# A change to a kernel

A Trainium2 kernel in raw Bass. Each change is traced through the code before it is run; then its result is given, and at the end why.

## The inputs

From the reference program:

~~~python
D_MODEL = 1024
BATCH = 1
SEQ = 1024
DEPTH = 2
GRID_W = 64
CTX_LEN = 256
N_MIXERS = 2
MIXER_MLA = 0
MIXER_CONV = 1
N_HEADS = 8
QK_NOPE = 128
QK_ROPE = 64
V_HEAD = 128
Q_LORA = 256
KV_LORA = 128
CONV_W = 3
D_FF = ((8 * D_MODEL + 3 * 256 - 1) // (3 * 256)) * 256
ROPE_THETA = 10000.0
NORM_EPS = 1e-6
Q_BLOCK = 128
ATTN_SCALE = 1.0 / math.sqrt(QK_NOPE + QK_ROPE)
N_MLA_LAYERS = (DEPTH + N_MIXERS - 1) // N_MIXERS
N_CONV_LAYERS = DEPTH // N_MIXERS
kernel_name = "hybrid_mla_shortconv_dit_block"
_drawn_inputs = setup_inputs
def setup_inputs(seed: int = 0) -> dict:
    key = jax.random.key(seed)
    ks = jax.random.split(key, 24)
    f32 = jnp.float32
    def nrm(k, shape, scale):
        return jax.random.normal(k, shape, f32) * scale
    def gain(k, shape):
        return 1.0 + 0.02 * jax.random.normal(k, shape, f32)
    d = D_MODEL
    return {
        "x": nrm(ks[0], (BATCH, SEQ, d), 1.0),
        "c": nrm(ks[1], (BATCH, d), 1.0),
        "ctx": nrm(ks[2], (BATCH, CTX_LEN, d), 1.0),
        "c_ctx": nrm(ks[3], (d,), 1.0),
        "ada_w": nrm(ks[4], (DEPTH, d, 6 * d), 0.5 * d ** -0.5),
        "ada_b": nrm(ks[5], (DEPTH, 6 * d), 0.02),
        "norm_mix": gain(ks[6], (DEPTH, d)),
        "norm_ffn": gain(ks[7], (DEPTH, d)),
        "mla_w_dq": nrm(ks[8], (N_MLA_LAYERS, d, Q_LORA), d ** -0.5),
        "mla_q_norm": gain(ks[9], (N_MLA_LAYERS, Q_LORA)),
        "mla_w_uq": nrm(ks[10], (N_MLA_LAYERS, Q_LORA, N_HEADS * (QK_NOPE + QK_ROPE)), Q_LORA ** -0.5),
        "mla_w_dkv": nrm(ks[11], (N_MLA_LAYERS, d, KV_LORA + QK_ROPE), d ** -0.5),
        "mla_kv_norm": gain(ks[12], (N_MLA_LAYERS, KV_LORA)),
        "mla_w_ukv": nrm(ks[13], (N_MLA_LAYERS, KV_LORA, N_HEADS * (QK_NOPE + V_HEAD)), KV_LORA ** -0.5),
        "mla_w_o": nrm(ks[14], (N_MLA_LAYERS, N_HEADS * V_HEAD, d), (N_HEADS * V_HEAD) ** -0.5),
        "conv_w_in": nrm(ks[15], (N_CONV_LAYERS, d, 3 * d), d ** -0.5),
        "conv_w": nrm(ks[16], (N_CONV_LAYERS, CONV_W, d), CONV_W ** -0.5),
        "conv_w_out": nrm(ks[17], (N_CONV_LAYERS, d, d), d ** -0.5),
        "ffn_w_gate": nrm(ks[18], (DEPTH, d, D_FF), d ** -0.5),
        "ffn_w_up": nrm(ks[19], (DEPTH, d, D_FF), d ** -0.5),
        "ffn_w_down": nrm(ks[20], (DEPTH, D_FF, d), D_FF ** -0.5),
        "final_norm": gain(ks[21], (d,)),
    }
def setup_inputs(seed=0):
    import zlib
    import numpy as np
    out = dict(_drawn_inputs(seed))
    spreads = {}
    factors = {'ctx': 6.91,
     'norm_mix': 4.946,
     'norm_ffn': 6.331,
     'mla_q_norm': 8.0,
     'mla_kv_norm': 8.0,
     'final_norm': 2.752}
    for name, (base, spread) in spreads.items():
        noise = np.random.default_rng([zlib.crc32(name.encode()), seed]).standard_normal(out[name].shape)
        drawn = base * np.exp(spread * noise) if base else spread * noise
        out[name] = __import__('jax').numpy.asarray(drawn.astype(out[name].dtype))
    for name, factor in factors.items():
        out[name] = (out[name] * factor).astype(out[name].dtype)
    return out
~~~

## The kernel

This version passes the check below. Parts that the changes do not touch are left out, as marked.

~~~python
from collections import defaultdict
from contextlib import ExitStack
import numpy as np
import concourse.bass as bass
from concourse import mybir
F32 = mybir.dt.float32
F32R = mybir.dt.float32r
ALU = mybir.AluOpType
ACT = mybir.ActivationFunctionType
AX_X = mybir.AxisListType.X
P = 128
D = 1024
# ... lines 13 to 15 left out
KD = D // P
# ... lines 17 to 23 left out
CONV_BLOCKS = D // (2 * P)
# ... lines 25 to 29 left out
N_PE_MOD = 2 * KD
N_ATT_MOD = 4 * KD
PRO_TILES = 4
W_KV, W_KR, W_Q0, W_Q1 = range(PRO_TILES)
MASK16 = [(p + 16) % 32 for p in range(32)]
COND = 32
SEL_BANK = (4, 5)
# ... lines 37 to 41 left out
    def add(self, name, k=1):
        self.n[name] += k
    def at(self, name, back=0):
# ... lines 45 to 66 left out
        group = gb + 2 if k >= 6 else gb + 1
# ... lines 68 to 76 left out
        group, at = (gb, k + 2) if k + 2 < KT else (gb + 1, k + 2 - KT)
# ... lines 78 to 135 left out
AFTER = [(mod_col(0, SHIFT2), 2), (mod_col(1, SHIFT1), 3), (mod_col(1, SHIFT2), 4)]
GATES = [mod_col(0, GATE1), mod_col(0, GATE2), mod_col(1, GATE1), mod_col(1, GATE2)]
A, B = 0, 1
def wo_at(n):
    return PRO_TILES + (0, 1, 2, 3, 4, 5, 8, 9)[n]
def f0_at(n):
    return PRO_TILES + (n + 6 if n < 2 else n + 8)
CONV_AT = PRO_TILES + 8 + 6 * FFN_BLOCKS
# ... lines 144 to 156 left out
        out.extend(((phase, blk, name, f), at, slot) for name, f, at, slot in tiles)
# ... lines 158 to 241 left out
def build(nc, x_t, ctx_t, cc, c_row, ada_pe, ada_rows, vec, consts, rope, head_w, stream, out_t):
    ctx = ExitStack()
# ... lines 244 to 249 left out
    ident = sb("ident", [P], F32, 0)
    ones = sb("ones", [P], F32, 512)
    mods = sb("mods", [96], F32, 1024)
    vecs = sb("vecs", [163], F32, 1408)
    ctx_mod = sb("ctx_mod", [16], F32, 2080)
    svec = sb("svec", [5, KD], F32, 2144)
    sel = sb("sel", [2], F32, 2336)
# ... lines 257 to 266 left out
    bias_sb = sb("bias_sb", [PRO_TILES, 2], F32, 2720)
# ... lines 268 to 285 left out
    ada_ring = sb("ada_ring", [8, D], F32, K0)
    rx = [sb("rxa", [HT], F32, K0 + 34816), sb("rxc", [TC], F32, K0 + 32768), sb("rxb", [HT], F32, H0 + 32768)]
    A0 = K0 + 45056
    pw = sb("pw", [PRO_TILES, D], F32, A0)
    sw_hi = sb("sw_hi", [PRO_TILES, D], F32R, A0 + 16384)
    sw_lo = sb("sw_lo", [PRO_TILES, D], F32R, A0 + 32768)
    cw_hi, cw_lo = sb("cw_hi", [2, D], F32R, A0 + 49152), sb("cw_lo", [2, D], F32R, A0 + 57344)
# ... lines 293 to 295 left out
    ada_row = sb("ada_row", [D], F32, R0 + 4096)
# ... lines 297 to 309 left out
    cond = sb("cond", [KD, COND], F32, X0 + 11264)
    one_col = sb("one_col", [COND], F32, X0 + 12288)
# ... lines 312 to 367 left out
        tile, part = {"A11": (0, 0), "S3": (0, 0), "A12": (0, 1), "S4": (0, 1), "A21": (1, 0), "S1": (1, 0),
                      "A22": (1, 1)}[name]
        return rq[:, 2 * mat + tile, part * HT:(part + 1) * HT]
    ps = ctx.enter_context(nc.psum_tensor("ps", [P, 8, 512], F32))
    flat = ps[:].rearrange("p b n -> p (b n)")
    def sem(name):
        return ctx.enter_context(nc.semaphore("s_" + name))
    in_small, in_ctx, in_tab, in_row = (sem(n) for n in ("in_small", "in_ctx", "in_tab", "in_row"))
    in_x = [sem(f"in_x{k}") for k in range(KD)]
    in_xh = [[sem(f"in_x{half}{n}") for n in range(2)] for half in "ab"]
    in_ada = [sem(f"in_ada{k}") for k in range(8)]
    in_raw = [sem("in_raw0"), sem("in_raw1")]
    in_pw = [sem(f"in_pw{n}") for n in range(PRO_TILES)]
    x_top, sw_top, sw_low, shift_set, bias_mm, kv_t, q_t, q_first = (
        sem(n) for n in "x_top sw_top sw_low shift_set bias_mm kv_t q_t q_first".split())
    ada_row_a, ada_row_v, ada_sel, bias_row_set, bias_sel, bias_set, x_sq, sq_mm, sq_row = (
        sem(n) for n in "ada_row_a ada_row_v ada_sel bias_row_set bias_sel bias_set x_sq sq_mm sq_row".split())
    in_mod = [sem("in_mod0"), sem("in_mod1")]
    in_head, out_done = sem("in_head"), sem("out_done")
    in_modf = sem("in_modf")
    const_set, silu_done, ada_mm, mod_set, mod_p, mod_c, mod_out, mod_used, sv_set = (
        sem(n) for n in "const_set silu_done ada_mm mod_set mod_p mod_c mod_out mod_used sv_set".split())
    sqd, sqa, st_sum, st_sd, st_dg, st_bc, st_rs, n_lo = (
        sem(n) for n in "sqd sqa st_sum st_sd st_dg st_bc st_rs n_lo".split())
    t_hi, t_lo, pj, dn, xe = (sem(n) for n in ("t_hi", "t_lo", "pj", "dn", "xe"))
    kv_sq, q_sq, kr_t, kr_sh, kr_rot, kv_done, kr_done, q_done, tok_t, tok_h, tok_done = (
        sem(n) for n in "kv_sq q_sq kr_t kr_sh kr_rot kv_done kr_done q_done tok_t tok_h tok_done".split())
    hw_h, hw_l, uv_h, uv_l, rg, ra, rd, s_mm, mx, ex, ri, pv, ol_r, ol_l, q_sh, q_rot, q_ready = (
        sem(n) for n in "hw_h hw_l uv_h uv_l rg ra rd s_mm mx ex ri pv ol_r ol_l q_sh q_rot q_ready".split())
    o_h, sil, gm, cs, zm, gl, fin = (sem(n) for n in ("o_h", "sil", "gm", "cs", "zm", "gl", "fin"))
    v = sem("v")
    wait_end = sem("wait_end")
    in_q = [sem(f"in_q{n}") for n in range(4)]
    in_dn = [sem("in_dn0"), sem("in_dn1")]
    op_h, op_l, op_sum, prod = sem("op_h"), sem("op_l"), sem("op_sum"), sem("prod")
    b_sum, b_h, b_l, b_set = sem("b_sum"), sem("b_h"), sem("b_l"), sem("b_set")
# ... lines 404 to 410 stand in the diff
    sq_end, fin_a, fin_p = sem("sq_end"), sem("fin_a"), sem("fin_p")
    sq_last = [tmp[0], tmp[1], ab[0], ab[1]]
    HALF = (slice(0, HT), slice(HT, T))
    ALL = slice(None)
    def acc_of(j):
        if j == J_XB:
            return rstd[0]
        if j in (J_MIX + 2, J_MIX + 6):
            return acc_a
        return acc[1 if j in (J_CTX, J_KVC, J_KVB, J_QB) else 0] if j < J_MIX else acc[j % 2]
    def sq_of(j, n):
        return (sq_a if j in (J_MIX + 2, J_MIX + 6) else sq)[n % 2]
    def rstd_of(j):
        if j <= J_XB:
            return rx[j]
        return rstd[1 if j in (J_KVC, J_KVB, J_QB) else 0] if j < J_MIX else rstd[j % 2]
    def squares_home(j, k):
        if j == J_CTX:
            return sq4[k % 4][:, TC * (k // 4):TC * (k // 4 + 1)]
        return sq4[k % 4][:]
    SOURCES = {"a": (x0[0], x0_hi[0], x0_lo[0], HT, 0), "ctx": (ctx_sb, ctx_hi, ctx_lo, TC, KD),
               "b": (x0[1], x0_hi[1], x0_lo[1], HT, 2 * KD)}
    def k_cols(t, first, end, k):
        return t[:, first:end, k * P:(k + 1) * P]
    def scaled(n, of):
        return (sw_hi[:, n, :], sw_lo[:, n, :]) if of == "lat" else (cw_hi[:, n, :], cw_lo[:, n, :])
    def bias_of(tile, of):
        return bias_sb[:, tile, of:of + 1]
# ... lines 439 to 461 left out
        return 3 * KD + 2 * KD * turn + KD * half + k + 1
    def cols_of(t, n, width):
        return t[:, n:n + width] if isinstance(n, int) else t[:, bass.ds(n, width)]
    block = ctx.enter_context(nc.Block())
    @block.sync
    def _(sp):
        C = Counts()
        def tile_in(n, k):
            if C.n["t_lo"] >= 2:
                sp.wait_ge(t_lo, C.at("t_lo", 1))
            sp.dma_start(raw[k][:], tile_of(stream, n)).then_inc(in_raw[k], 16)
            C.add("t_lo")
        def ada_in(group, n):
            if group:
                sp.wait_ge(ada_mm, n // 4 + 1)
            sp.dma_start(ada_ring[:, n, :], ada_pe[KD * (1 - group) + n]).then_inc(in_ada[n], 16)
        def x_half_in(half):
            for n in range(2):
                ks = slice(4 * n, 4 * n + 4)
                sp.dma_start(x0[half][:, ks, :], x_view[:, ks, HALF[half]]).then_inc(in_xh[half][n], 16)
        sp.dma_start(ident[:], consts[:, 0:P]).then_inc(in_small, 16)
        sp.dma_start(cc_sb[:].rearrange("p k j -> p (k j)"), cc).then_inc(in_small, 16)
        sp.dma_start(ones[:], consts[:, P:2 * P]).then_inc(in_small, 16)
        sp.dma_start(vecs[:], vec).then_inc(in_small, 16)
        x_view = x_t.rearrange("(k p) t -> p k t", p=P)
# ... lines 487 to 493 stand in the diff
            ada_in(1, n)
        x_half_in(1)
        sp.dma_start(tab[:].rearrange("p a t -> p (a t)"), rope).then_inc(in_tab, 16)
        def head_in(n):
            sp.wait_ge(uv_l, C.at("uv_l"))
            sp.dma_start(hraw[:], tile_of(head_w, n)).then_inc(in_head, 16)
            C.add("uv_l")
        def mod_in(n, k):
            sp.wait_ge(mod_p, C.at("mod_p", 1))
            sp.dma_start(mod_raw[:, k, :], tile_of(ada_rows, n)).then_inc(in_mod[k], 16)
            C.add("mod_p")
        sp.wait_ge(pj, 4)
        sp.dma_start(hraw[:], head_w[0]).then_inc(in_head, 16)
        C.add("uv_l")
        sp.wait_ge(pj, 6)
        sp.dma_start(row_a[:], c_row.partition_broadcast(P)).then_inc(in_row, 16)
        for k in range(2):
            sp.dma_start(mod_raw[:, k, :], ada_rows[k]).then_inc(in_mod[k], 16)
        C.add("mod_p", 2)
        head_in(1)
        with sp.Fori(0, PASSES) as i:
            C.enter(i, {"uv_l": 2, "mod_p": 8})
            for j in range(2):
                head_in(i * 2 + (2 + j))
                for k in range(4):
# ... lines 519 to 522 left out
        def stream_in(first, end):
            for n in range(first, end):
# ... lines 525 to 610 left out
    def _(pe):
# ... lines 612 to 632 left out
                    last = nc.tensor.matmul(ps[:, bank, t:t + 1], part[:, t * P:(t + 1) * P], ones[:, 0:1],
                                            start=n == 0, stop=n == len(parts) - 1)
            last.then_inc(st_sum, 1)
        def square_rounds(j, bank, first, end):
            for k in range(first, end):
                pe.wait_ge(x_sq, KD * j + k + 1)
                at = COND * (k % 4)
                nc.tensor.matmul(ps[at:at + COND, bank, 0:job_cols(j)], one_col[:], squares_home(j, k),
                                 start=k < 4, stop=k >= 4).then_inc(sq_mm, 1)
        def job_bcast(j):
            pe.wait_ge(st_dg, j + 1)
            if j >= 1:
                pe.wait_ge(st_rs, j)
            for t in range(job_cols(j) // P):
                last = nc.tensor.matmul(ps[:, job_banks(j)[1], t * P:(t + 1) * P], ones[:], diag[:, t, :],
                                        start=True, stop=True)
            last.then_inc(st_bc, 1)
        def ada_rounds(group, bank):
            for part in range(2):
                ada_round(group, part, bank)
        def ada_round(group, part, bank):
            for n in range(4 * part, 4 * part + 4):
                pe.wait_ge(in_ada[n], 16 * (group + 1))
            for k in range(KD):
                j = k % 4
# ... lines 658 to 663 stand in the diff
            for m in range(KD):
                last = nc.tensor.matmul(ps[:, SEL_BANK[group], 2 * m:2 * m + 2], ada_row[:, m * P:(m + 1) * P], sel[:],
                                        start=True, stop=True)
            last.then_inc(ada_sel, 1)
        def bias_rounds(bank):
            pe.wait_ge(shift_set, 1)
            for k in range(KD):
                j = k % 4
                last = nc.tensor.matmul(ps[COND * j:COND * (j + 1), bank, :], cond[:, k, :],
                                        k_cols(pw, 0, PRO_TILES, k), start=k < 4, stop=k >= 4)
            last.then_inc(bias_mm, 1)
        def bias_select():
            pe.wait_ge(bias_row_set, 1)
            for n in range(PRO_TILES):
                last = nc.tensor.matmul(ps[:, SEL_BANK[1], 2 * n:2 * n + 2],
                                        bias_row[:, n * P:(n + 1) * P], sel[:], start=True, stop=True)
            last.then_inc(bias_sel, 1)
        def project(tile, bank, of, hooks=()):
            _, hi, lo, cols, first = SOURCES[of]
# ... lines 683 to 689 stand in the diff
                for at, what, *args in hooks:
                    if at == k and k < KD - 1:
                        what(*args)
            last.then_inc(pj, 1)
            for at, what, *args in hooks:
                if at == KD - 1:
                    what(*args)
# ... lines 697 to 707 stand in the diff
        job_sum(J_CTX)
        project(W_KV, 2, "ctx")
        pe.wait_ge(q_t, 2)
        project(W_KR, 3, "ctx", ((0, ada_select, 1), (1, square_rounds, J_XB, 1, 0, 4), (5, job_bcast, J_CTX)))
        project(W_KV, 0, "a", ((0, bias_rounds, 4), (4, square_rounds, J_XB, 1, 4, KD), (KD - 1, bias_select)))
        pe.wait_ge(sq_row, J_XB + 1)
        project(W_KR, 1, "a", ((0, job_sum, J_XB), (3, job_bcast, J_XB), (5, job_sum, J_QA)))
        def tiles_ready(phase, blk, name, f):
            if phase == "conv" and blk == 0 and name != "out":
                pe.wait_ge(cv_l, CONV_FIRST.index((name, f)) + 1)
                return
            pe.wait_ge(t_lo, TILE_N[phase, blk, name, f] + 1)
        kinds = []
        def ring(kind):
            if len(kinds) >= 2:
                if kinds[-2] in SPLIT_KINDS:
                    pe.wait_ge(rd, C.at("rd", int(kinds[-1] in SPLIT_KINDS)))
                else:
                    pe.wait_ge(ra, C.at("ra", 1))
            kinds.append(kind)
            C.add("ra")
            if kind in SPLIT_KINDS:
                C.add("rd")
            return 5 + (len(kinds) - 1) % 2
        def scores_part(group, n):
# ... lines 733 to 776 left out
        def out_part(d, m):
# ... lines 778 to 785 left out
            low = wo_lo if pair_n == 0 else w_lo
            for f in range(4):
# ... lines 788 to 792 left out
                last = nc.tensor.matmul(out, low[w], hi, start=False, stop=f == 3)
# ... lines 794 to 799 left out
        def item(kind, gb, k, last_pass=False):
            if kind == "S":
                return scores_part(gb, k)
            if kind == "T":
# ... lines 804 to 806 left out
                for j in range(4):
                    last = nc.tensor.transpose(ps[:, bank, j * P:(j + 1) * P],
                                               pbuf[:, 4 * (gb % 2) + j, k * P:(k + 1) * P], ident[:])
# ... lines 810 to 846 left out
        project(W_KV, 2, "b", ((1, job_bcast, J_QA), (2, job_sum, J_KVC), (5, job_bcast, J_KVC)))
        pe.wait_ge(kr_t, 1)
        project(W_KR, 3, "b", ((0, job_sum, J_KVA), (3, job_bcast, J_KVA)))
# ... lines 850 to 854 left out
        project(W_Q0, 3, "b", ((4, job_bcast, J_KVB),))
        project(W_Q1, 4, "b")
# ... lines 857 to 860 left out
        for b in TOK_ORDER:
            for t in range(min(4, KT - 4 * b)):
                last = nc.tensor.transpose(ps[:, 5 + b, t * P:(t + 1) * P],
                                           kvf[:, (4 * b + t) * P:(4 * b + t + 1) * P], ident[:])
# ... lines 865 to 1030 left out
        def conv(turn, job_b, job_a):
            for blk in range(CONV_BLOCKS):
                first, end = blk == 0, blk == CONV_BLOCKS - 1
                for e, (name, half, f) in enumerate(CONV_E):
                    tiles_ready("conv", blk, name, f)
                    if e >= 4 or not first:
# ... lines 1037 to 1044 left out
                    for k in range(KD):
# ... lines 1046 to 1048 left out
                        if first and e == 3 and k == 1:
                            job_sum(job_b)
                        if first and e == 4 and k == 1:
# ... lines 1052 to 1057 left out
                down_late(D_CONV + 2 * blk + 1, GL_CONV + 4 * blk + 3, job_a if end else None,
                          job_a if end else None)
# ... lines 1060 to 1088 left out
        for bank in (4, 5):
# ... lines 1090 to 1093 left out
    def _(act):
# ... lines 1095 to 1105 left out
            nc.scalar.activation(dst, src, ACT.Square).then_inc(sqd, 1)
        def job_sqrt(j):
            n = job_cols(j) // P
            act.wait_ge(st_sum, j + 1)
            if j >= 1:
                act.wait_ge(st_dg, j)
            nc.scalar.activation(sd[:, 0:n], ps[:, job_banks(j)[0], 0:n], ACT.Sqrt, bias=eps_c[:, 0:1],
                                 scale=1.0 / job_n(j)).then_inc(st_sd, 1)
        def job_out(j):
            act.wait_ge(st_bc, j + 1)
            copy(rstd_of(j)[:, 0:job_cols(j)], ps[:, job_banks(j)[1], 0:job_cols(j)]).then_inc(st_rs, 1)
        def tile_hi(dst, k, *free):
            C.add(f"in_raw{k}", 16)
            act.wait_ge(in_raw[k], C.at(f"in_raw{k}"))
            for sem_value in free:
                act.wait_ge(*sem_value)
            copy(dst, raw[k][:]).then_inc(t_hi, 1)
        def squares_tops(j, of, first=0, end=KD):
            full, hi, _, cols, _ = SOURCES[of]
            for k in range(first, end):
                n = KD * j + k
                act.wait_ge(in_ctx if of == "ctx" else in_xh["ab".index(of)][k // 4], 16)
                if k >= 4 and j != J_CTX:
                    act.wait_ge(sq_mm, n - 3)
                nc.scalar.activation(squares_home(j, k), full[:, k, :], ACT.Square).then_inc(x_sq, 1)
                copy(hi[:, k, :], full[:, k, :]).then_inc(x_top, 1)
# ... lines 1132 to 1146 stand in the diff
            act.wait_ge(st_sum, {J_KVC: J_CTX, J_KVA: J_QA, J_KVB: J_KVC}[j] + 1)
            nc.scalar.activation(acc_of(j)[:, 0:job_cols(j)], kvf[:, at:at + job_cols(j)], ACT.Square,
                                 bias=bias_of(W_KV, of), scale=1.0).then_inc(kv_sq, 1)
        def q_squares(j):
            act.wait_ge(q_t, 2 if j == J_QA else 4)
            act.wait_ge(st_sum, (J_XA if j == J_QA else J_KVB) + 1)
            nc.scalar.activation(acc_of(j)[:], tmp[0][:], ACT.Square, bias=bias_of(W_Q0, 0), scale=1.0)\
                .then_inc(q_sq, 1)
            nc.scalar.activation(sq[0][:], tmp[1][:], ACT.Square, bias=bias_of(W_Q1, 0), scale=1.0).then_inc(q_sq, 1)
        entries = [0]
        def ring_out(kind, k, gb, par, group_n):
            bank = 5 + entries[0] % 2
            entries[0] += 1
            C.add("rg")
            act.wait_ge(rg, C.at("rg"))
            if kind == "W":
                copy(wa_hi[:].rearrange("p k n -> p (k n)"), ps[:, bank, 0:QK * P]).then_inc(ra, 1)
            elif kind == "Q":
                copy(qa[par][0][:, HALF[k]], ps[:, bank, :]).then_inc(ra, 1)
            elif kind == "R":
                if k == 0 and (C.i is not None or C.n["q_ready"]):
                    act.wait_ge(q_ready, C.at("q_ready"))
                if k == 0:
                    C.add("q_ready")
                copy(qsb[k][:], ps[:, bank, :]).then_inc(ra, 1)
# ... lines 1172 to 1180 left out
        def top(phase, blk, name, f, *free):
# ... lines 1182 to 1185 left out
        def prepare(what, n, half=None):
            if what == "wo":
                top("out", 0, "wo", n, (q_ready, HEADS))
# ... lines 1189 to 1200 left out
            nc.scalar.activation(pbuf[:, buf, :], flat[:, TK * (j % 2):TK * (j % 2 + 1)], ACT.Exp,
                                 bias=nmax[:, j % 2:j % 2 + 1], scale=SCALE, accum_out=rsum[:, buf:buf + 1])\
                .then_inc(ex, 1)
        def item(kind, gb, k, group_n=0):
            if kind == "X":
                exp_tile(gb, k)
            elif kind in RING_KINDS:
                ring_out(kind, k, gb, head_parity(gb), group_n)
            elif kind == "HW":
                head_hi()
            elif kind == "UV":
                value_hi(head_parity(gb))
        def group(gb, last_pass, group_n):
            for kind, turn, k in group_script(gb, last_pass):
                item(kind, turn, k, group_n)
                if kind == "PV":
                    if last_pass and (gb, k) in PREP:
                        prepare(*PREP[gb, k])
        def mods_to_place(i):
            C.add("mod_p", 8)
            act.wait_ge(mod_p, C.at("mod_p"))
            copy(cols_of(mods, i * 8 + N_PE_MOD, 8), mod_new[:]).then_inc(mod_out, 1)
            C.add("mod_out")
        act.wait_ge(in_small, 64)
        act.wait_ge(const_set, 1)
# ... lines 1226 to 1237 stand in the diff
        job_sqrt(J_CTX)
        squares_tops(J_XB, "b", 4, KD)
        job_out(J_CTX)
        act.wait_ge(bias_mm, 1)
        copy(bias_row[:], ps[:, 4, :]).then_inc(bias_row_set, 1)
        square_row(J_XB, 1)
        item("HW", -3, 0)
        item("UV", -3, 0)
        act.wait_ge(bias_set, 1)
        job_sqrt(J_XB)
        q_squares(J_QA)
        kv_squares(J_KVC, T, 1, 1)
        job_out(J_XB)
        job_sqrt(J_QA)
        kv_squares(J_KVA, 0, 2, 0)
        item("W", -3, 0)
        job_out(J_QA)
        job_sqrt(J_KVC)
        job_out(J_KVC)
        job_sqrt(J_KVA)
        kv_squares(J_KVB, HT, 3, 0)
        act.wait_ge(q_done, 2)
        job_out(J_KVA)
        item("R", -3, 0)
        job_sqrt(J_KVB)
# ... lines 1263 to 1267 left out
        nc.scalar.activation(warm, eps_c[:, 0:1], ACT.Sqrt).then_inc(warmed, 1)
        for at, b in enumerate(TOK_ORDER):
# ... lines 1270 to 1274 left out
        for entry in FIRST_ITEMS:
            item(*entry)
            if entry == QUERY_B_SUM:
                job_sqrt(J_QB)
                act.wait_ge(warmed, 1)
                nc.scalar.activation(warm, eps_c[:, 0:1], ACT.Exp).then_inc(warmed, 1)
# ... lines 1281 to 1297 left out
        def h_top_of(turn, half, k):
            shift, _ = AFTER[turn]
            act.wait_ge(h_mul, KD * (2 * turn + half) + k + 1)
            nc.scalar.activation(h[0][:, k, HALF[half]], tmp[k % 2][:], ACT.Identity,
                                 bias=mods[:, shift + k:shift + k + 1], scale=1.0).then_inc(h_top, 1)
# ... lines 1303 to 1307 left out
        def h_full_of(turn, k):
            shift, _ = AFTER[turn]
            act.wait_ge(h_mul, KD * (2 * turn + B) + k + 1)
            nc.scalar.activation(b_full[k // KH][:, k % KH, :], tmp[k % 2][:], ACT.Identity,
                                 bias=mods[:, shift + k:shift + k + 1], scale=1.0).then_inc(b_set, 1)
# ... lines 1313 to 1402 left out
        def ffn_wino(phase, turn, d_before, jobs_b, jobs_a):
            s0 = 0 if phase == "f0" else WINO
            for f in range(2):
                top(phase, 0, "down", f, (dn, 8 * d_before + 8))
# ... lines 1407 to 1437 left out
        def final(jobs_b):
# ... lines 1439 to 1447 left out
            for m in range(KD - 2, KD):
                nc.scalar.mul(x[:, m, HALF[B]], x[:, m, HALF[B]],
# ... lines 1450 to 1469 left out
        def conv(turn, jobs_b, jobs_a):
            for blk in range(CONV_BLOCKS):
                first, end = blk == 0, blk == CONV_BLOCKS - 1
                d = D_CONV + 2 * blk
                for f in range(2):
                    top("conv", blk, "out", f, (dn, 8 * d))
                gate_out(blk, "c", A, 0)
                gate_out(blk, "b", A, 0)
                if first:
                    job_sqrt(jobs_b)
                gate_out(blk, "c", A, 1)
                if first:
# ... lines 1482 to 1487 left out
                if not end:
                    top("conv", blk + 1, "c", 0, free)
                    top("conv", blk + 1, "x", 0, free)
                else:
                    top("f1", 0, "gate", 0, free)
                    top("f1", 0, "up", 0, free)
                gate_out(blk, "c", B, 1)
                free = (pj, conv_pj(blk, "x", B, 1))
                if not end:
                    top("conv", blk + 1, "c", 1, free)
                    gate_out(blk, "b", B, 0)
                    top("conv", blk + 1, "x", 1, free)
                    top("conv", blk + 1, "b", 0, (pj, conv_pj(blk, "b", B, 0)))
                    gate_out(blk, "b", B, 1)
                    top("conv", blk + 1, "b", 1, (pj, conv_pj(blk, "b", B, 1)))
                    continue
                top("f1", 0, "gate", 1, free)
                gate_out(blk, "b", B, 0)
                top("f1", 0, "up", 1, free)
# ... lines 1507 to 1517 left out
        for n in range(4, 6):
            top("out", 0, "wo", n)
# ... lines 1520 to 1524 left out
        for n in range(6, 8):
            top("out", 0, "wo", n)
# ... lines 1527 to 1529 left out
        for f in range(2):
            top("f0", 0, "gate", f)
            top("f0", 0, "up", f)
# ... lines 1533 to 1538 left out
        act.wait_ge(sv_set, 1)
# ... lines 1540 to 1551 left out
    def _(dve):
        C = Counts()
        def own(ins):
            ins.then_inc(v, 1)
            C.add("v")
            dve.wait_ge(v, C.at("v"))
        def lo_part(dst, full, hi):
            return nc.vector.tensor_tensor(dst, full, hi.bitcast(F32), ALU.subtract)
        def job_diag(j):
            n = job_cols(j) // P
            dve.wait_ge(st_sd, j + 1)
            own(nc.vector.reciprocal(rr[:, 0:n], sd[:, 0:n]))
            if j >= 1:
                dve.wait_ge(st_bc, j)
            nc.vector.tensor_tensor(diag[:, 0:n, :], ident[:].unsqueeze(1).broadcast_to([P, n, P]),
                                    rr[:, 0:n].unsqueeze(2).broadcast_to([P, n, P]), ALU.mult).then_inc(st_dg, 1)
        def tile_lo(dst, hi, k):
            C.add("t_hi")
            dve.wait_ge(t_hi, C.at("t_hi"))
            lo_part(dst, raw[k][:], hi).then_inc(t_lo, 1)
        own(nc.vector.memset(eps_c[:], EPS))
        own(nc.vector.memset(one_col[:], 0.0))
        own(nc.vector.memset(one_col[:, 0:1], 1.0))
        nc.vector.memset(cond[:], 0.0).then_inc(const_set, 1)
        def scale_vec(row, mod_scale, w):
            return nc.vector.scalar_tensor_tensor(out=svec[:, row, :], in0=mod_scale, scalar=1.0,
                                                  in1=norm_w[:, w * KD:(w + 1) * KD], op0=ALU.add, op1=ALU.mult)
        def lows(of, first, end):
            full, hi, lo, _, at = SOURCES[of]
            for k in range(first, end):
# ... lines 1582 to 1592 stand in the diff
            nc.vector.tensor_copy(ada_row[:, HT:D], ps[:, bank, :]).then_inc(ada_row_v, 1)
        def ada_picked(group):
            dve.wait_ge(ada_sel, group + 1)
            return ps[:, SEL_BANK[group], 0:2 * KD].rearrange("p (m j) -> p j m", j=2)
        dve.wait_ge(in_small, 64)
        own(nc.vector.tensor_reduce(sel[:], ident[:].rearrange("p (j n) -> p n j", n=COND)[:, 0:2, :], AX_X, ALU.add))
        def by_rstd(dst, bank, x_job, n_pj):
            n = job_cols(x_job)
            dve.wait_ge(pj, n_pj)
            dve.wait_ge(st_rs, x_job + 1)
            return nc.vector.tensor_tensor(dst, ps[:, bank, 0:n], rx[x_job][:, 0:n], ALU.mult)
        def latents(j, at, of):
            part = kvf[:, at:at + job_cols(j)]
            dve.wait_ge(st_rs, j + 1)
            own(nc.vector.tensor_scalar(part, part, bias_of(W_KV, of), kvn_w, ALU.add, ALU.mult))
            own(nc.vector.tensor_tensor(part, part, rstd_of(j)[:, 0:job_cols(j)], ALU.mult))
            own(nc.vector.tensor_copy(ckv_hi[:, at:at + job_cols(j)], part))
            own(lo_part(ckv_lo[:, at:at + job_cols(j)], part, ckv_hi[:, at:at + job_cols(j)]))
            nc.vector.memset(mx_raw[:], 0.0).then_inc(kv_done, 1)
        def keys_in(n, bank, x_job, n_pj, of):
            cols = job_cols(x_job)
            part = rsb[n % 2][:, 0:cols]
            if n:
                by_rstd(part, bank, x_job, n_pj).then_inc(kr_t, 1)
            dve.wait_ge(kr_t, n + 1)
            own(nc.vector.tensor_scalar(part, part, bias_of(W_KR, of), None, ALU.add))
            if n:
                nc.vector.stream_shuffle(rsh[n % 2][:], rsb[n % 2][:], MASK16).then_inc(kr_sh, 1)
                if n == 2:
                    dve.wait_ge(kr_sh, 2)
        def keys_out(n, at, cols):
            if n == 1:
                dve.wait_ge(kr_rot, 1)
            own(nc.vector.tensor_copy(kr_hi[:, at:at + cols], rsb[n % 2][:, 0:cols]))
            lo_part(kr_lo[:, at:at + cols], rsb[n % 2][:, 0:cols], kr_hi[:, at:at + cols]).then_inc(kr_done, 1)
        def queries(j, half, parts=range(QK)):
            dve.wait_ge(st_rs, j + 1)
            for k in parts:
                own(nc.vector.tensor_scalar(tmp[k][:], tmp[k][:], bias_of(W_Q0 + k, 0), qn_w[:, k:k + 1], ALU.add,
# ... lines 1632 to 1655 left out
        def rope_done(k, par, first):
# ... lines 1657 to 1660 left out
            low = q[64:128, HALF[k]]
            last = lo_part(low, qsb[k][64:128, :], low)
            if k == 0 and first:
# ... lines 1664 to 1668 left out
        def to_x(d, m, gate):
# ... lines 1670 to 1673 left out
            nc.vector.scalar_tensor_tensor(out=x[:, m, HALF[half]], in0=ps[:, out_bank(d, m), :],
                                           scalar=mods[:, gate + m:gate + m + 1], in1=x[:, m, HALF[half]],
                                           op0=ALU.mult, op1=ALU.add).then_inc(xe, 1)
        def low(phase, blk, name, f):
# ... lines 1678 to 1685 left out
        def prepare(what, n, half=None):
            if what == "wo":
                low("out", 0, "wo", n)
            else:
                split_head(n, half)
        def mods_ready():
            first = slice(N_PE_MOD, N_PE_MOD + N_ATT_MOD - 8)
            dve.wait_ge(mod_out, HEADS // 2 - 1)
            own(nc.vector.tensor_tensor(mods[:, first], mods[:, first], adab[:, first], ALU.add))
            scale_vec(2, mods[:, mod_col(0, SCALE2):mod_col(0, SCALE2) + KD], 1).then_inc(sv_set, 1)
# ... lines 1696 to 1703 left out
        def row_max(j):
            C.add("s_mm")
            dve.wait_ge(s_mm, C.at("s_mm"))
            own(nc.vector.tensor_reduce(mx_raw[:, j % 2:j % 2 + 1], flat[:, TK * (j % 2):TK * (j % 2 + 1)], AX_X,
# ... lines 1708 to 1710 left out
        def row_inverse(gb):
            C.add("ex", 4)
            dve.wait_ge(ex, C.at("ex"))
            first = 4 * (gb % 2)
            own(nc.vector.reciprocal(rinv[:, first:first + 4], rsum[:, first:first + 4]))
            nc.vector.tensor_tensor(inv_diag[:], ident[:].unsqueeze(1).broadcast_to([P, 4, P]),
                                    rinv[:, first:first + 4].unsqueeze(2).broadcast_to([P, 4, P]), ALU.mult)\
# ... lines 1718 to 1745 left out
        def mod_row(gb, k):
            n = 2 * gb + k
            C.add(f"in_mod{k}", 16)
            dve.wait_ge(in_mod[k], C.at(f"in_mod{k}"))
            if n == 0 and (C.i is not None or C.n["mod_out"]):
                dve.wait_ge(mod_out, C.at("mod_out"))
            nc.vector.scalar_tensor_tensor(out=mod_raw[:, k, :], in0=mod_raw[:, k, :], scalar=1.0, in1=row_a[:],
                                           op0=ALU.mult, op1=ALU.mult, accum_out=mod_new[:, n:n + 1])\
                .then_inc(mod_p, 1)
        def group(gb, last_pass):
            for kind, turn, k in group_script(gb, last_pass):
                if kind == "PV":
                    if k in MOD_AT:
                        mod_row(gb, MOD_AT[k])
                    if last_pass and (gb, k) in PREP:
                        prepare(*PREP[gb, k])
                    if last_pass and gb == 3 and 2 <= k:
                        to_x(D_OUT, k - 2, GATES[0])
                    if last_pass and (gb, k) == (2, 8):
                        mods_ready()
                item(kind, turn, k)
                if last_pass and (kind, gb, k) == ("PV", 3, KT - 1):
                    value_split()
        lows("a", 0, KD)
        job_diag(J_XA)
# ... lines 1771 to 1784 stand in the diff
        job_diag(J_CTX)
        both = ada_picked(1)
        own(nc.vector.tensor_tensor(cond[:, :, 0], both[:, 0, :], adab[:, 0:KD], ALU.add))
        nc.vector.tensor_tensor(cond[:, :, 1], both[:, 1, :], adab[:, 0:KD], ALU.add).then_inc(shift_set, 1)
        lows("b", 4, KD)
        dve.wait_ge(pj, 4)
        by_rstd(kvf[:, T:TK], 2, J_CTX, 3).then_inc(kv_t, 1)
        by_rstd(rsb[0][:, 0:TC], 3, J_CTX, 4).then_inc(kr_t, 1)
        item("HW", -3, 0)
        item("UV", -3, 0)
        own(nc.vector.memset(olat_hi[:].bitcast(F32), 0.0))
        nc.vector.memset(olat_lo[:].bitcast(F32), 0.0).then_inc(ol_l, 1)
        for t in uv[1]:
            own(nc.vector.memset(t[:].bitcast(F32), 0.0))
        by_rstd(kvf[:, 0:HT], 0, J_XA, 5).then_inc(kv_t, 1)
        dve.wait_ge(bias_sel, 1)
        nc.vector.tensor_copy(bias_sb[:].rearrange("p n j -> p (n j)"),
                              ps[:, SEL_BANK[1], 0:2 * PRO_TILES]).then_inc(bias_set, 1)
        dve.wait_ge(bias_set, 1)
        job_diag(J_XB)
        keys_in(0, 3, J_CTX, 4, 1)
        keys_out(0, T, TC)
        job_diag(J_QA)
        keys_in(1, 1, J_XA, 6, 0)
        item("W", -3, 0)
        job_diag(J_KVC)
# ... lines 1811 to 1832 left out
        for at, b in enumerate(TOK_ORDER):
# ... lines 1834 to 1855 left out
        def h_scaled(turn, half, k):
            _, row = AFTER[turn]
            if k >= 2:
                dve.wait_ge(n_lo, n_lo_at(turn, half, k - 2))
            nc.vector.scalar_tensor_tensor(out=tmp[k % 2][:], in0=x[:, k, HALF[half]], scalar=svec[:, row, k:k + 1],
                                           in1=rstd[half][:], op0=ALU.mult, op1=ALU.mult).then_inc(h_mul, 1)
        def h_low(turn, half, k):
            shift, _ = AFTER[turn]
            dve.wait_ge(h_top, KD * (2 * turn + half) + k + 1)
            nc.vector.scalar_tensor_tensor(out=h[1][:, k, HALF[half]], in0=tmp[k % 2][:],
                                           scalar=mods[:, shift + k:shift + k + 1], in1=h[0][:, k, HALF[half]].bitcast(F32),
                                           op0=ALU.add, op1=ALU.subtract).then_inc(n_lo, 1)
        def h_chunks(turn, half, first, end):
            for k in range(first, end):
# ... lines 1870 to 1889 left out
        def mod_row_f(n):
            dve.wait_ge(in_modf, 16 * (n + 1))
            nc.vector.scalar_tensor_tensor(out=mod_raw_f[:], in0=mod_raw_f[:], scalar=1.0, in1=row_f[:],
                                           op0=ALU.mult, op1=ALU.mult, accum_out=mods[:, 48 + n:49 + n])\
# ... lines 1894 to 1941 left out
        def b_low(phase, name):
            top, low = operand_b[name]
            dve.wait_ge(b_h, 4 * turn_of(phase) + ("T2", "T3", "T1", "T4").index(name) + 1)
            lo_part(low, operand_full[name], top).then_inc(b_l, 1)
# ... lines 1946 to 1977 left out
        def row_f_at(s, n):
            for row in ROWS_OF.get(s, ())[n:n + 1]:
                mod_row_f(row)
# ... lines 1981 to 2092 left out
        def ffn_wino(phase, turn, gate, job_b, job_a):
            s0 = 0 if phase == "f0" else WINO
            for f in range(2):
                low(phase, 0, "down", f)
# ... lines 2097 to 2113 left out
            for s in range(s0, s0 + WINO):
                wino_block(s, gate, job_a)
                if s == WINO - 2:
                    dve.wait_ge(modf_c, N_F0_MOD)
                    own(nc.vector.tensor_tensor(mods[:, 48:96], mods[:, 48:96], adab[:, 48:96], ALU.add))
                    scale_vec(3, mods[:, mod_col(1, SCALE1):mod_col(1, SCALE1) + KD], 2).then_inc(sv_set, 1)
                    scale_vec(4, mods[:, mod_col(1, SCALE2):mod_col(1, SCALE2) + KD], 3).then_inc(sv_set, 1)
        def conv_start(turn, gate):
            d = down_at(WINO - 1) + 3
            dve.wait_ge(sv_set, 3)
# ... lines 2124 to 2175 left out
        def conv(turn, gate, job_b, job_a):
            for f in range(2):
                own(nc.vector.memset(zb[f][:], 0.0))
            for blk in range(CONV_BLOCKS):
                first, end = blk == 0, blk == CONV_BLOCKS - 1
                d_a, d_b = D_CONV + 2 * blk, D_CONV + 2 * blk + 1
                for f in range(2):
                    low("conv", blk, "out", f)
                product(blk, A, 0)
                if first:
# ... lines 2186 to 2190 left out
                if not end:
                    low("conv", blk + 1, "c", 0)
                    low("conv", blk + 1, "x", 0)
                else:
                    low("f1", 0, "gate", 0)
                    low("f1", 0, "up", 0)
# ... lines 2197 to 2201 left out
                if not end:
                    low("conv", blk + 1, "c", 1)
                else:
                    low("f1", 0, "gate", 1)
# ... lines 2206 to 2211 left out
                if not end:
                    low("conv", blk + 1, "x", 1)
                else:
                    low("f1", 0, "up", 1)
                for m in range(5, KD):
                    to_x(d_a, m, gate)
                if not end:
                    low("conv", blk + 1, "b", 0)
                gated(blk, B, 1)
                if not end:
                    for m in range(4):
                        to_x(d_b, m, gate)
                    low("conv", blk + 1, "b", 1)
# ... lines 2225 to 2238 left out
        own(nc.vector.tensor_tensor(mods[:, rest], mods[:, rest], adab[:, rest], ALU.add))
# ... lines 2240 to 2244 left out
        for n in range(4, 6):
            low("out", 0, "wo", n)
# ... lines 2247 to 2249 left out
        low("out", 0, "wo", 6)
        to_x(D_OUT + 1, 6, GATES[0])
        low("out", 0, "wo", 7)
# ... lines 2253 to 2257 left out
        for f in range(2):
            low("f0", 0, "gate", f)
            low("f0", 0, "up", f)
# ... lines 2261 to 2267 left out
        dve.wait_ge(sv_set, 1)
# ... lines 2269 to 2329 left out
def kernel(x, c, ctx, c_ctx, ada_w, ada_b, norm_mix, norm_ffn, mla_w_dq, mla_q_norm, mla_w_uq, mla_w_dkv,
# ... lines 2331 to 2380 left out
    arrays = {
        "x_t": np.asarray(x)[0].T, "ctx_t": np.asarray(ctx)[0].T, "cc": cc, "c_row": np.asarray(c)[0],
# ... lines 2383 to 2392 left out
~~~

## The check

Each version is built for the chip and then run in the instruction-level simulator with its race detector on. The run must end, and the outputs must be finite and agree with the reference within bounds. A version can fail by a data race, a semaphore race, a deadlock, NaN or inf, wrong values, a read of memory that it has not written, or a refusal by the build. The simulator fills memory that was never written with NaN and refuses most reads of bytes that still belong to an earlier tile.

## Change 1, to the kernel above

~~~diff
--- before.py
+++ after.py
@@ -404,7 +404,7 @@
     part_1, part_in, corner_act, corner_full, corner_top, dn_h, dn_l = (
         sem(n) for n in "part_1 part_in corner_act corner_full corner_top dn_h dn_l".split())
     in_cv, cv_h, cv_l = [sem(f"in_cv{n}") for n in range(6)], sem("cv_h"), sem("cv_l")
-    warmed = sem("warmed")
+    warmed, sv_ctx = sem("warmed"), sem("sv_ctx")
     gp = sem("gp")
     modf_c = sem("modf_c")
     h_mul, h_top = sem("h_mul"), sem("h_top")
@@ -487,7 +487,7 @@
         x_half_in(0)
         for n in range(KD):
             ada_in(0, n)
-        for n in range(PRO_TILES):
+        for n in (W_Q0, W_Q1, W_KV, W_KR):
             sp.dma_start(pw[:, n, :], stream[n]).then_inc(in_pw[n], 16)
         sp.dma_start(ctx_sb[:], ctx_t.rearrange("(k p) t -> p k t", p=P)).then_inc(in_ctx, 16)
         for n in range(KD):
@@ -658,6 +658,21 @@
                 last = nc.tensor.matmul(ps[COND * j:COND * (j + 1), bank + part, :], cond[:, k, :],
                                         k_cols(ada_ring, 4 * part, 4 * part + 4, k), start=k < 4, stop=k >= 4)
             last.then_inc(ada_mm, 1)
+        def ada_tiles(part, bank):
+            for n in range(4 * part, 4 * part + 4):
+                pe.wait_ge(in_ada[n], 16)
+                for k in range(KD):
+                    j = k % 4
+                    last = nc.tensor.matmul(ps[COND * j:COND * (j + 1), bank + part, (n % 4) * P:(n % 4 + 1) * P],
+                                            cond[:, k, :], ada_ring[:, n, k * P:(k + 1) * P], start=k < 4, stop=k >= 4)
+            last.then_inc(ada_mm, 1)
+        def ada_select_half(part):
+            pe.wait_ge(ada_row_v if part else ada_row_a, 1)
+            for m in range(4 * part, 4 * part + 4):
+                last = nc.tensor.matmul(ps[:, SEL_BANK[0], 2 * m:2 * m + 2], ada_row[:, m * P:(m + 1) * P], sel[:],
+                                        start=True, stop=True)
+            if part:
+                last.then_inc(ada_sel, 1)
         def ada_select(group):
             pe.wait_ge(ada_row_a, group + 1)
             pe.wait_ge(ada_row_v, group + 1)
@@ -683,7 +698,7 @@
             w_top, w_low = scaled(tile, "ctx" if of == "ctx" else "lat")
             for k in range(KD):
                 pe.wait_ge(n_lo, first + k + 1)
-                pe.wait_ge(sw_low, (KD if of == "ctx" else 0) + k + 1)
+                pe.wait_ge(sw_low, (2 * KD if of == "ctx" else KD if tile in (W_KV, W_KR) else 0) + k + 1)
                 w = slice(k * P, (k + 1) * P)
                 last = mm3(ps[:, bank, 0:cols], (w_top, w_low), (ALL, w), (hi, lo), (ALL, k, ALL),
                            k == 0, k == KD - 1)
@@ -697,11 +712,12 @@
         pe.wait_ge(in_small, 64)
         pe.wait_ge(silu_done, 1)
         square_rounds(J_XA, 0, 0, KD)
-        ada_round(0, 0, 2)
+        ada_tiles(0, 2)
         job_sum(J_XA)
-        ada_round(0, 1, 2)
+        ada_select_half(0)
+        ada_tiles(1, 2)
+        ada_select_half(1)
         job_bcast(J_XA)
-        ada_select(0)
         project(W_Q0, 0, "a")
         project(W_Q1, 1, "a", ((6, square_rounds, J_CTX, 2, 0, KD),))
         ada_rounds(1, 4)
@@ -1132,15 +1148,16 @@
         def square_row(j, bank):
             act.wait_ge(sq_mm, KD * (j + 1))
             copy(acc_of(j)[:, 0:job_cols(j)], ps[:, bank, 0:job_cols(j)]).then_inc(sq_row, 1)
-        def scaled_tops(of):
-            top, row, end = (sw_hi, 1, PRO_TILES) if of == "lat" else (cw_hi, 0, 2)
-            act.wait_ge(sv_set, 1)
-            for n in range(end):
+        def scaled_tops(of, first, end):
+            top, row = (sw_hi, 1) if of == "lat" else (cw_hi, 0)
+            act.wait_ge(sv_set if of == "lat" else sv_ctx, 1)
+            for n in range(first, end):
                 act.wait_ge(in_pw[n], 16)
             for k in range(KD):
-                nc.scalar.mul(k_cols(top, 0, end, k), k_cols(pw, 0, end, k), svec[:, row, k:k + 1]).then_inc(sw_top, 1)
+                nc.scalar.mul(k_cols(top, first, end, k), k_cols(pw, first, end, k), svec[:, row, k:k + 1])\
+                    .then_inc(sw_top, 1)
         def ada_row_out(group, bank):
-            act.wait_ge(ada_mm, 2 * group + 2)
+            act.wait_ge(ada_mm, 2 * group + (2 if group else 1))
             copy(ada_row[:, 0:HT], ps[:, bank, :]).then_inc(ada_row_a, 1)
         def kv_squares(j, at, n, of):
             act.wait_ge(kv_t, n)
@@ -1226,12 +1243,13 @@
         nc.scalar.activation(cond[:, :, 0:2], cc_sb[:], ACT.Silu).then_inc(silu_done, 1)
         squares_tops(J_XA, "a")
         square_row(J_XA, 0)
+        ada_row_out(0, 2)
         job_sqrt(J_XA)
-        ada_row_out(0, 2)
+        scaled_tops("lat", W_Q0, PRO_TILES)
         job_out(J_XA)
-        scaled_tops("lat")
+        scaled_tops("lat", W_KV, W_Q0)
         squares_tops(J_CTX, "ctx")
-        scaled_tops("ctx")
+        scaled_tops("ctx", W_KV, W_Q0)
         square_row(J_CTX, 2)
         squares_tops(J_XB, "b", 0, 4)
         ada_row_out(1, 4)
@@ -1582,11 +1600,13 @@
                 dve.wait_ge(x_top, at + k + 1)
                 lo_part(lo[:, k, :], full[:, k, :], hi[:, k, :]).then_inc(n_lo, 1)
         def scaled_lows(of, first, end):
-            top, low, row, n, at = ((sw_hi, sw_lo, 1, PRO_TILES, 0) if of == "lat" else (cw_hi, cw_lo, 0, 2, KD))
-            for k in range(first, end):
+            top, low, row = (sw_hi, sw_lo, 1) if of == "lat" else (cw_hi, cw_lo, 0)
+            at = 2 * KD if of == "ctx" else 0 if first == W_Q0 else KD
+            for k in range(KD):
                 dve.wait_ge(sw_top, at + k + 1)
-                nc.vector.scalar_tensor_tensor(out=k_cols(low, 0, n, k), in0=k_cols(pw, 0, n, k),
-                                               scalar=svec[:, row, k:k + 1], in1=k_cols(top, 0, n, k).bitcast(F32),
+                nc.vector.scalar_tensor_tensor(out=k_cols(low, first, end, k), in0=k_cols(pw, first, end, k),
+                                               scalar=svec[:, row, k:k + 1],
+                                               in1=k_cols(top, first, end, k).bitcast(F32),
                                                op0=ALU.mult, op1=ALU.subtract).then_inc(sw_low, 1)
         def ada_row_out(group, bank):
             dve.wait_ge(ada_mm, 2 * group + 2)
@@ -1771,14 +1791,16 @@
         ada_row_out(0, 3)
         both = ada_picked(0)
         own(nc.vector.tensor_tensor(mods[:, KD:2 * KD], both[:, 0, :], adab[:, KD:2 * KD], ALU.add))
+        scale_vec(1, mods[:, KD:2 * KD], 0).then_inc(sv_set, 1)
         own(nc.vector.tensor_tensor(ctx_mod[:, KD:2 * KD], both[:, 1, :], adab[:, KD:2 * KD], ALU.add))
-        own(scale_vec(0, ctx_mod[:, KD:2 * KD], 0))
-        scale_vec(1, mods[:, KD:2 * KD], 0).then_inc(sv_set, 1)
+        scale_vec(0, ctx_mod[:, KD:2 * KD], 0).then_inc(sv_ctx, 1)
         dve.wait_ge(sv_set, 1)
-        scaled_lows("lat", 0, KD)
+        scaled_lows("lat", W_Q0, PRO_TILES)
+        scaled_lows("lat", W_KV, W_Q0)
         lows("ctx", 0, KD)
         by_rstd(tmp[0][:], 0, J_XA, 1).then_inc(q_t, 1)
-        scaled_lows("ctx", 0, KD)
+        dve.wait_ge(sv_ctx, 1)
+        scaled_lows("ctx", W_KV, W_Q0)
         by_rstd(tmp[1][:], 1, J_XA, 2).then_inc(q_t, 1)
         lows("b", 0, 4)
         ada_row_out(1, 5)
~~~

### Trace

1. The diff in order.
   - New semaphore `sv_ctx`.
   - SP loads `pw` in the order 2, 3, 0, 1 (`W_Q0, W_Q1, W_KV, W_KR`).
   - PE gains `ada_tiles` (banks 2 and 3, `ada_ring`, `ada_mm`) and `ada_select_half` (bank 4, `ada_row`, `sel`, `ada_sel`).
   - `project` waits on new `sw_low` counts.
   - The PE prologue is reordered around `job_sum` and `job_bcast`.
   - ACT `scaled_tops` takes a tile range, and `ada_row_out(0, 2)` waits for `ada_mm` 1 and moves before `job_sqrt`.
   - DVE `scaled_lows` takes a tile range, and `svec` row 1 is written before row 0, with row 0 signalled on `sv_ctx`.

2. `ada_tiles` addressing. Part 0 has n = 0..3 and writes bank 2, columns 0:128, 128:256, 256:384, 384:512. Part 1 has n = 4..7 and writes bank 3 at the same columns, from `n % 4`. The weights are `cond[:, k, :]`, 32 columns, into partitions 32j. The moving operand `ada_ring[:, n, k*P:(k+1)*P]` is tile n's share of the old `k_cols(ada_ring, 4*part, 4*part+4, k)`. The values are the same and all 512 columns by 128 partitions are written.

3. Do the repeated `start` flags destroy sums? For n = 0, k = 0..3 start quadrants 0..3, then k = 4..7 accumulate in them. For n = 1, k = 0 clears the bits of bank 2, quadrant 0. The Trainium skill's PSUM page says that `first_mm` clears bits, not data, over bank by quadrant. Tile n = 0 has already received both of its matmuls in each quadrant, so no open group is cut. The last trip, n = 3 and k = 7, closes the same way.

4. Counts on `ada_mm`. The increment stands after both loops, so part 0 gives 1 and part 1 gives 2. MATMULs complete in program order by the TensorE page, so 1 covers bank 2. SP `ada_in(1, n)` waits `n // 4 + 1`, still the part that consumed ring slot n. PE's `in_ada[n]` waits for 16 precede the `ada_mm` that lets the second load start, so only the first load can meet them.

5. Early ACT copy. `act.wait_ge(ada_mm, 2 * group + (2 if group else 1))` gives 1 for group 0 and 4 for group 1. At 1, ACT reads bank 2 while PE goes on to `job_sum`. DVE still waits for 2 and reads bank 3. ACT fills `ada_row[:, 0:512]`; `ada_select_half(0)` waits `ada_row_a` 1 and reads m = 0..3, exactly those columns. Half 1 waits `ada_row_v` 1 and reads columns 512:1024. DVE writes the upper half and PE's half 0 reads the lower: disjoint bytes. The group 1 overwrite waits for `ada_mm` 4, after both halves' reads in PE order.

6. Does the first half of the select hit the `job_sum(J_XA)` bank before `job_sqrt` reads it? The select writes bank 4, and the old ACT order hid any sharing. `job_banks` is left out. The printed prologue already has `job_sum(J_CTX)` right after `ada_rounds(1, 4)`, while ACT still has bank 4 and DVE bank 5 to copy, which argues that the J_CTX sum uses neither bank. Nothing printed places J_XA in bank 4. Whether `acc[0]` overlaps `ada_row` at R0 + 4096 is also in left-out lines; no printed address overlaps.

7. Bank 4 columns. Half 0 writes 0:8, half 1 writes 8:16, each pair once with start and stop. Only half 1 increments `ada_sel`, to 1, and in-order completion covers both. DVE's `ada_picked(0)` then reads 0:16.

8. Does `ada_rounds(1, 4)` overwrite bank 4 before DVE's second read of `both`? That read is now after `scale_vec(1)`. PE first runs `project(W_Q0, 0, "a")`, which waits `sw_low` 1; DVE issues that after the `own` on the `ctx_mod` operation. The read is finished by then.

9. Scale vectors. Row 1 is written after the `own` on `mods` and raises `sv_set` to 1; row 0 is written after the `own` on `ctx_mod` and raises `sv_ctx` to 1. ACT waits `sv_set` for "lat" and `sv_ctx` for "ctx". DVE waits `sv_set` before the lat lows and `sv_ctx` before the ctx lows. The rows are separate bytes, so ACT reading row 1 does not meet the write of row 0. Later `sv_set` counts are unchanged, since the prologue still adds one.

10. Scaled weight counts. ACT order: lat tiles 2:4 give `sw_top` 1..8, lat 0:2 give 9..16, ctx 0:2 give 17..24. DVE bases are 0, KD = 8 and 2*KD = 16. Call by call, k = 0 waits 1, 9, 17 and k = 7 waits 8, 16, 24. `sw_low` runs through the same three ranges. PE waits k+1 for W_Q0 and W_Q1, 8+k+1 for lat W_KV and W_KR, 16+k+1 for ctx. The later "b" projections get the same split. `cw_hi` has two tiles, matching 0:2.

11. DMA order. `in_pw[n]` stays indexed by tile, and ACT waits for 2 and 3, then 0 and 1. DVE's reads of `pw` follow from `sw_top`. `bias_rounds` waits `shift_set`, which DVE raises after `scaled_lows("ctx", ...)`, so every tile has landed.

12. Is there a cycle? PE tiles(0) lets ACT copy; PE `job_sum` needs `square_row`, which ACT does before that copy. ACT `job_sqrt` then lets DVE do `job_diag`; PE tiles(1) lets DVE copy; select half 1 gives `ada_sel`; DVE gives `sv_set`; ACT makes the Q tops. PE `job_bcast` needs only `st_dg` 1, already raised by DVE, so ACT's later `job_out` proceeds. DVE's wait for tops 9..16 is met after `job_out`. The ctx tops follow the x tops that `lows("ctx")` needs, and `by_rstd` needs `pj` 1 and `st_rs` 1, neither behind it. PE's ctx square hook needs `x_sq` from `squares_tops(J_CTX)`, with no wait back on PE. No cycle forms.

13. Bank reuse. Bank 2 is taken by the J_CTX squares after PE has waited `ada_row_a`, and bank 3 by W_KR after `ada_row_v`. Bank 0 goes to W_Q0 after ACT's `square_row(J_XA, 0)`: PE's wait on `ada_row_a` follows that copy through ACT's in-order queue and the copy's own completion increment.

14. New operands are fp32 matmuls of 128 or 2 columns within one bank, and SBUF slices on ACT and DVE; each is legal. One semaphore more stays under the 256 on the core, of which some are reserved.

15. Weighing: the riskiest new access is DVE's later read of bank 4 for `ctx_mod`, closed by `pe.wait_ge(n_lo, ...)` being followed by the `sw_low` wait. The remaining doubt is the hidden bank and address map of step 6. The forecast is that the check is passed.

Verdict before the run: it passes the check (chance of passing: 88 in 100).

### Result

The version failed with a data race.

~~~text
RaceCondition: Single-core race (core 0)
READ(sel_55) without proper synchronization with prior op WRITE(sel_55) which is DVE instruction #5, but this READ is only synchronized with DVE instructions through #4.
Prior Instruction I-15694 : DVE TensorReduce wait:S[s_in_small]>=64 out=[dt.float32@sel_55_set:[[2, 128], [1, 2]]] in=[dt.float32@ident_49_set:[[128, 128], [1, 2], [32, 4]]] op=AluOpType.add axis=AxisListType.X  update:S[s_v]++1
Current Instruction I-851 :  PE Matmult wait:S[s_ada_row_a]>=1 out=[dt.float32@ps_set+2048:[[4096, 128], [1, 2]]] in=[dt.float32@sel_55_set:[[2, 128], [1, 2]], dt.float32@ada_row_99_set:[[1024, 128], [1, 128]]] start_tensor_calc=True stop_tensor_calc=True tile_size=(128, 128) tile_position=(0, 0) 
~~~

## Trying a fix

The message says that PE matmul I-851 reads `sel` while ordered only behind DVE instruction #4, and that DVE instruction #5, the `tensor_reduce`, writes `sel`. Its wait `ada_row_a` >= 1 and output at element 2048, bank 4 column 0, identify it as m = 0 of `ada_select_half(0)`. Counted from the code, DVE runs three `own` memsets, the `cond` memset raising `const_set` (#4), then the `sel` reduction (#5). ACT waits `const_set`, so `ada_row_a` carries PE only to #4. The old `ada_select(0)` also waited `ada_row_v`; the line `pe.wait_ge(ada_row_v if part else ada_row_a, 1)` drops that for half 0. A DVE signal after #5 is needed. `n_lo` 1 comes from `lows("a", 0, KD)`, behind the `own` wait on #5, without waiting for the upper row half as `ada_row_v` would.

~~~diff
--- before.py
+++ after.py
@@ -668,4 +668,5 @@
             last.then_inc(ada_mm, 1)
         def ada_select_half(part):
+            pe.wait_ge(n_lo, 1)
             pe.wait_ge(ada_row_v if part else ada_row_a, 1)
             for m in range(4 * part, 4 * part + 4):
~~~

`n_lo` 1 follows the completed `sel` write, and `project` already waits for this same count. The first low part needs only `x_top` 1 from ACT, so no cycle forms, and no count changes. `ada_select` and `bias_select` still wait on later DVE signals. The remaining risk is hidden: `job_banks` could show a bank shared with the early select, or with `project(W_Q0, 0, "a")` before ACT's later `job_out(J_XA)`. That seems unlikely. Chance of passing: 82 in 100.

The patched version passed the check.

The run confirms that `n_lo` 1 closes the race and that no later clash shows in the simulator; the patched version was not run on a chip. It cures the fault and keeps the whole change. Half 0 now also waits for the first low part; for half 1 `ada_row_v` already sufficed. The forecast says `bias_select` waits "on later DVE signals", but its `bias_row_set` comes from ACT; `shift_set`, waited for earlier in `bias_rounds`, is DVE's.

## Why change 1 failed

The rule, from the Trainium skill's architecture page: engines synchronise only through semaphores, and unsynced access is a real hazard. Besides the dropped wait, `job_bcast(J_XA)` protected the read: it stood before `ada_select(0)` and waits for `st_dg`, which DVE raises later. The new order puts it after both halves. A chip is exposed too, since no wait there orders PE's read after the reduce (not run).

The trace in hindsight. Step 5 went wrong. It says "`ada_select_half(0)` waits `ada_row_a` 1 and reads m = 0..3, exactly those columns", and so checks only one of the matmul's two operands. Step 1 had listed `sel` for this function, yet no later step asked who writes it or which semaphore carries that write to PE.

Step 1 also noted that the prologue was reordered around `job_bcast`, but no step asked what its `st_dg` wait had covered for the select behind it.

Step 6 is weak as well: that the J_CTX sum avoids banks 4 and 5 shows nothing about the bank of J_XA. Its open doubt was not the fault, and the patched version passes with that order kept.

The counts in steps 4 and 10 recompute correctly: `ada_mm` 1 and 2, `sw_top` 1 to 24. The bank 4 read that step 15 called riskiest was not the fault.

To carry over. When a wait on one engine's semaphore is split, dropped or moved later, list every earlier write of that engine which the wait also covered, and check each operand of the instruction behind it, small constants such as `sel` included.
